# Expert-lookup phase of the PEER layer: reordering of the PSUM-to-SBUF token copies, their buffers and the waits around them

A Trainium2 kernel in raw Bass, reviewed for correctness before it was run.

## The reference

~~~python
import math
import jax, jax.numpy as jnp
from jax import lax
import numpy as np
D_MODEL = 2048
BATCH = 1
SEQ = 256
DEPTH = 1
DEC_BATCH = 8
DEC_SEQ = 4
PAST_LEN = 2048
PAGE_SIZE = 128
MIX_WIDTH = D_MODEL
MLSTM_WIDTH = MIX_WIDTH // 2
MLSTM_HEADS = 4
MLSTM_HEAD_DIM = MLSTM_WIDTH // MLSTM_HEADS
MLSTM_CHUNK = 64
SSM_WIDTH = MIX_WIDTH - MLSTM_WIDTH
SSM_GROUP = 16
SSM_GROUPS = SSM_WIDTH // SSM_GROUP
SSM_STATE = 64
PLE_DIM = 256
PEER_HEADS = 8
PEER_KEYS = 128
PEER_EXPERTS = PEER_KEYS * PEER_KEYS
PEER_TOPK = 16
PEER_KEY_DIM = 128
PEER_BLOCK = 128
EPS = 1e-6
OFF_Q = 0
OFF_K = OFF_Q + MLSTM_WIDTH
OFF_V = OFF_K + MLSTM_WIDTH
OFF_O = OFF_V + MLSTM_WIDTH
OFF_I = OFF_O + MLSTM_WIDTH
OFF_F = OFF_I + MLSTM_HEADS
OFF_U = OFF_F + MLSTM_HEADS
IN_COLS = OFF_U + SSM_WIDTH
kernel_name = 'hymba_mlstm_s5_peer_decode_step'
def rmsnorm(x, g):
    x32 = x.astype(jnp.float32)
    y = x32 * lax.rsqrt(jnp.mean(x32 * x32, axis=-1, keepdims=True) + EPS)
    return (y * g.astype(jnp.float32)).astype(x.dtype)
def mlstm_chunkwise(q, k, v, ig, lf, C0, n0, m0):
    f32 = jnp.float32
    Bt, S, H, dh = q.shape
    L = math.gcd(S, MLSTM_CHUNK)
    nc = S // L
    def to_chunks(t):
        t = t.astype(f32).reshape((Bt, nc, L, H) + t.shape[3:])
        return jnp.swapaxes(jnp.moveaxis(t, 1, 0), 2, 3)
    qc, kc, vc, igc, lfc = (to_chunks(t) for t in (q, k, v, ig, lf))
    causal = jnp.tril(jnp.ones((L, L), dtype=bool))
    def step(carry, inp):
        C, n, m = carry
        qb, kb, vb, igb, lfb = inp
        b = jnp.cumsum(lfb, axis=-1)
        dmat = jnp.where(causal, b[..., :, None] - b[..., None, :] + igb[..., None, :], -jnp.inf)
        inter = b + m[..., None]
        m_t = jnp.maximum(inter, jnp.max(dmat, axis=-1))
        w_intra = jnp.exp(dmat - m_t[..., None])
        w_inter = jnp.exp(inter - m_t)
        s = jnp.einsum('bhtd,bhsd->bhts', qb, kb) * w_intra
        num = w_inter[..., None] * jnp.einsum('bhtd,bhde->bhte', qb, C) + jnp.einsum('bhts,bhse->bhte', s, vb)
        den = w_inter * jnp.einsum('bhtd,bhd->bht', qb, n) + jnp.sum(s, axis=-1)
        hb = num / jnp.maximum(jnp.abs(den), jnp.exp(-m_t))[..., None]
        b_last = b[..., -1]
        dec = b_last[..., None] - b + igb
        m_new = jnp.maximum(b_last + m, jnp.max(dec, axis=-1))
        kw = kb * jnp.exp(dec - m_new[..., None])[..., None]
        sc = jnp.exp(b_last + m - m_new)
        C_new = sc[..., None, None] * C + jnp.einsum('bhsd,bhse->bhde', kw, vb)
        n_new = sc[..., None] * n + jnp.sum(kw, axis=-2)
        return (C_new, n_new, m_new), hb
    (C1, n1, m1), hs = lax.scan(step, (C0.astype(f32), n0.astype(f32), m0.astype(f32)),
                                (qc, kc, vc, igc, lfc))
    hs = jnp.swapaxes(jnp.moveaxis(hs, 0, 1), 2, 3).reshape(Bt, S, H, dh)
    return hs, C1, n1, m1
def _complex_affine_combine(e1, e2):
    a1r, a1i, b1r, b1i = e1
    a2r, a2i, b2r, b2i = e2
    return (a2r * a1r - a2i * a1i,
            a2r * a1i + a2i * a1r,
            a2r * b1r - a2i * b1i + b2r,
            a2r * b1i + a2i * b1r + b2i)
def s5_scan(u, A_re, A_im, B_re, B_im, C_re, C_im, Dd, log_dt, s0_re, s0_im):
    f32 = jnp.float32
    u = u.astype(f32)
    A_re, A_im, B_re, B_im, C_re, C_im, Dd, log_dt, s0_re, s0_im = (
        t.astype(f32) for t in (A_re, A_im, B_re, B_im, C_re, C_im, Dd, log_dt, s0_re, s0_im))
    dt = jnp.exp(log_dt)[:, None]
    mag = jnp.exp(dt * A_re)
    ab_re = mag * jnp.cos(dt * A_im)
    ab_im = mag * jnp.sin(dt * A_im)
    den = A_re * A_re + A_im * A_im
    xr = ab_re - 1.0
    f_re = (xr * A_re + ab_im * A_im) / den
    f_im = (ab_im * A_re - xr * A_im) / den
    Bb_re = f_re[..., None] * B_re - f_im[..., None] * B_im
    Bb_im = f_re[..., None] * B_im + f_im[..., None] * B_re
    bu_re = jnp.einsum('gpc,bsgc->bsgp', Bb_re, u)
    bu_im = jnp.einsum('gpc,bsgc->bsgp', Bb_im, u)
    bu_re = bu_re.at[:, 0].add(ab_re * s0_re - ab_im * s0_im)
    bu_im = bu_im.at[:, 0].add(ab_re * s0_im + ab_im * s0_re)
    a_re = jnp.broadcast_to(ab_re, bu_re.shape)
    a_im = jnp.broadcast_to(ab_im, bu_im.shape)
    _, _, st_re, st_im = lax.associative_scan(_complex_affine_combine, (a_re, a_im, bu_re, bu_im), axis=1)
    y = (jnp.einsum('gcp,bsgp->bsgc', C_re, st_re) - jnp.einsum('gcp,bsgp->bsgc', C_im, st_im)
         + Dd * u)
    return y, st_re[:, -1], st_im[:, -1]
def peer_ffn(c, w_q, keys, U, V):
    f32 = jnp.float32
    T, D = c.shape
    half = PEER_KEY_DIM // 2
    q = (c @ w_q).astype(f32).reshape(T, PEER_HEADS, PEER_KEY_DIM)
    kf = keys.astype(f32)
    s1 = jnp.einsum('thd,hkd->thk', q[..., :half], kf[:, 0])
    s2 = jnp.einsum('thd,hkd->thk', q[..., half:], kf[:, 1])
    v1, i1 = lax.top_k(s1, PEER_TOPK)
    v2, i2 = lax.top_k(s2, PEER_TOPK)
    cand = (v1[..., :, None] + v2[..., None, :]).reshape(T, PEER_HEADS, PEER_TOPK * PEER_TOPK)
    vs, ic = lax.top_k(cand, PEER_TOPK)
    e1 = jnp.take_along_axis(i1, ic // PEER_TOPK, axis=-1)
    e2 = jnp.take_along_axis(i2, ic % PEER_TOPK, axis=-1)
    idx = e1 * PEER_KEYS + e2
    g = jax.nn.softmax(vs, axis=-1)
    nb = -(-T // PEER_BLOCK)
    pad = nb * PEER_BLOCK - T
    cp = jnp.pad(c, ((0, pad), (0, 0))).reshape(nb, PEER_BLOCK, D)
    ip = jnp.pad(idx, ((0, pad), (0, 0), (0, 0))).reshape(nb, PEER_BLOCK, PEER_HEADS, PEER_TOPK)
    gp = jnp.pad(g, ((0, pad), (0, 0), (0, 0))).reshape(nb, PEER_BLOCK, PEER_HEADS, PEER_TOPK)
    def block(args):
        xb, ib, gb = args
        ub = jnp.take(U, ib, axis=0)
        act = jax.nn.gelu(jnp.einsum('thkd,td->thk', ub, xb).astype(f32)) * gb
        vb = jnp.take(V, ib, axis=0)
        return jnp.einsum('thk,thkd->td', act.astype(V.dtype), vb).astype(c.dtype)
    out = lax.map(block, (cp, ip, gp))
    return out.reshape(nb * PEER_BLOCK, D)[:T]
def hybrid_layer(h, p, C0, n0, m0, s0r, s0i, prm):
    f32 = jnp.float32
    Bt, S, _ = h.shape
    H, dh = MLSTM_HEADS, MLSTM_HEAD_DIM
    a = rmsnorm(h, prm['norm_mix'])
    z = a @ prm['w_in']
    q = z[..., OFF_Q:OFF_K].reshape(Bt, S, H, dh)
    k = z[..., OFF_K:OFF_V].reshape(Bt, S, H, dh) * (dh ** -0.5)
    v = z[..., OFF_V:OFF_O].reshape(Bt, S, H, dh)
    o = jax.nn.sigmoid(z[..., OFF_O:OFF_I].astype(f32))
    ig = z[..., OFF_I:OFF_F].astype(f32) + prm['b_igate'].astype(f32)
    lf = jax.nn.log_sigmoid(z[..., OFF_F:OFF_U].astype(f32) + prm['b_fgate'].astype(f32))
    u = z[..., OFF_U:].reshape(Bt, S, SSM_GROUPS, SSM_GROUP)
    hm, C1, n1, m1 = mlstm_chunkwise(q, k, v, ig, lf, C0, n0, m0)
    hm = hm * lax.rsqrt(jnp.mean(hm * hm, axis=-1, keepdims=True) + EPS)
    hm = hm.reshape(Bt, S, MLSTM_WIDTH) * prm['mlstm_norm'].astype(f32) * o
    ys, s1r, s1i = s5_scan(u, prm['ssm_A_re'], prm['ssm_A_im'], prm['ssm_B_re'], prm['ssm_B_im'],
                           prm['ssm_C_re'], prm['ssm_C_im'], prm['ssm_D'], prm['ssm_log_dt'], s0r, s0i)
    ys = jax.nn.gelu(ys.reshape(Bt, S, SSM_WIDTH))
    ys = ys * jax.nn.sigmoid(ys @ prm['w_glu'].astype(f32) + prm['b_glu'].astype(f32))
    mix = jnp.concatenate([hm, ys], axis=-1).astype(h.dtype) @ prm['w_out']
    h = h + mix
    c = rmsnorm(h, prm['norm_ffn'])
    h = h + peer_ffn(c.reshape(Bt * S, D_MODEL), prm['peer_w_q'], prm['peer_keys'],
                     prm['peer_u'], prm['peer_v']).reshape(Bt, S, D_MODEL)
    gate = jax.nn.sigmoid((rmsnorm(h, prm['norm_ple']) @ prm['w_ple_gate']).astype(f32))
    e = (p @ prm['w_ple_proj']).astype(f32)
    h = h + (e * gate).astype(h.dtype)
    return h, (C1, n1, m1, s1r, s1i)
def setup_inputs(seed: int = 0) -> dict:
    key = jax.random.key(seed)
    ks = jax.random.split(key, 40)
    f32 = jnp.float32
    L = DEPTH
    G, P = SSM_GROUPS, SSM_STATE
    def nrm(i, shape, scale):
        return jax.random.normal(ks[i], shape, f32) * scale
    return {
        'x_prompt': nrm(0, (BATCH, SEQ, D_MODEL), 1.0),
        'x_sample': nrm(1, (DEC_BATCH, DEC_SEQ, D_MODEL), 1.0),
        'state_mlstm_C': nrm(2, (L, DEC_BATCH, MLSTM_HEADS, MLSTM_HEAD_DIM, MLSTM_HEAD_DIM), 0.02),
        'state_mlstm_n': nrm(3, (L, DEC_BATCH, MLSTM_HEADS, MLSTM_HEAD_DIM), 0.1),
        'state_mlstm_m': nrm(4, (L, DEC_BATCH, MLSTM_HEADS), 1.0),
        'state_ssm_re': nrm(5, (L, DEC_BATCH, G, P), 0.1),
        'state_ssm_im': nrm(6, (L, DEC_BATCH, G, P), 0.1),
        'p_prompt': nrm(7, (L, BATCH, SEQ, PLE_DIM), 1.0),
        'p_sample': nrm(8, (L, DEC_BATCH, DEC_SEQ, PLE_DIM), 1.0),
        'norm_mix': 1.0 + nrm(9, (L, D_MODEL), 0.02),
        'w_in': nrm(10, (L, D_MODEL, IN_COLS), D_MODEL ** -0.5),
        'b_igate': nrm(11, (L, MLSTM_HEADS), 0.1),
        'b_fgate': jnp.linspace(3.0, 6.0, MLSTM_HEADS, dtype=f32)[None] + nrm(12, (L, MLSTM_HEADS), 0.1),
        'mlstm_norm': 1.0 + nrm(13, (L, MLSTM_WIDTH), 0.02),
        'ssm_A_re': -0.5 + nrm(14, (L, G, P), 0.01),
        'ssm_A_im': math.pi * jnp.arange(P, dtype=f32) + nrm(15, (L, G, P), 0.01),
        'ssm_B_re': nrm(16, (L, G, P, SSM_GROUP), (2 * SSM_GROUP) ** -0.5),
        'ssm_B_im': nrm(17, (L, G, P, SSM_GROUP), (2 * SSM_GROUP) ** -0.5),
        'ssm_C_re': nrm(18, (L, G, SSM_GROUP, P), P ** -0.5),
        'ssm_C_im': nrm(19, (L, G, SSM_GROUP, P), P ** -0.5),
        'ssm_D': nrm(20, (L, G, SSM_GROUP), 1.0),
        'ssm_log_dt': jax.random.uniform(ks[21], (L, G), f32, math.log(1e-3), math.log(1e-1)),
        'w_glu': nrm(22, (L, SSM_WIDTH, SSM_WIDTH), SSM_WIDTH ** -0.5),
        'b_glu': nrm(23, (L, SSM_WIDTH), 0.02),
        'w_out': nrm(24, (L, MIX_WIDTH, D_MODEL), MIX_WIDTH ** -0.5),
        'norm_ffn': 1.0 + nrm(25, (L, D_MODEL), 0.02),
        'peer_w_q': nrm(26, (L, D_MODEL, PEER_HEADS * PEER_KEY_DIM), D_MODEL ** -0.5),
        'peer_keys': nrm(27, (L, PEER_HEADS, 2, PEER_KEYS, PEER_KEY_DIM // 2), (PEER_KEY_DIM // 2) ** -0.5),
        'peer_u': nrm(28, (L, PEER_EXPERTS, D_MODEL), D_MODEL ** -0.5),
        'peer_v': nrm(29, (L, PEER_EXPERTS, D_MODEL), PEER_HEADS ** -0.5),
        'norm_ple': 1.0 + nrm(30, (L, D_MODEL), 0.02),
        'w_ple_gate': nrm(31, (L, D_MODEL, D_MODEL), D_MODEL ** -0.5),
        'w_ple_proj': nrm(32, (L, PLE_DIM, D_MODEL), PLE_DIM ** -0.5),
        'norm_final': 1.0 + nrm(33, (D_MODEL,), 0.02),
    }
def reference(x_prompt, x_sample, state_mlstm_C, state_mlstm_n, state_mlstm_m, state_ssm_re, state_ssm_im,
              p_prompt, p_sample, norm_mix, w_in, b_igate, b_fgate, mlstm_norm, ssm_A_re, ssm_A_im,
              ssm_B_re, ssm_B_im, ssm_C_re, ssm_C_im, ssm_D, ssm_log_dt, w_glu, b_glu, w_out, norm_ffn,
              peer_w_q, peer_keys, peer_u, peer_v, norm_ple, w_ple_gate, w_ple_proj, norm_final):
    f32 = jnp.float32
    H, dh, G, P = MLSTM_HEADS, MLSTM_HEAD_DIM, SSM_GROUPS, SSM_STATE
    bp = x_prompt.shape[0]
    hp, hs = x_prompt, x_sample
    outs_p = [[] for _ in range(5)]
    outs_s = [[] for _ in range(5)]
    for l in range(DEPTH):
        prm = {
            'norm_mix': norm_mix[l], 'w_in': w_in[l], 'b_igate': b_igate[l], 'b_fgate': b_fgate[l],
            'mlstm_norm': mlstm_norm[l], 'ssm_A_re': ssm_A_re[l], 'ssm_A_im': ssm_A_im[l],
            'ssm_B_re': ssm_B_re[l], 'ssm_B_im': ssm_B_im[l], 'ssm_C_re': ssm_C_re[l], 'ssm_C_im': ssm_C_im[l],
            'ssm_D': ssm_D[l], 'ssm_log_dt': ssm_log_dt[l], 'w_glu': w_glu[l], 'b_glu': b_glu[l],
            'w_out': w_out[l], 'norm_ffn': norm_ffn[l], 'peer_w_q': peer_w_q[l], 'peer_keys': peer_keys[l],
            'peer_u': peer_u[l], 'peer_v': peer_v[l], 'norm_ple': norm_ple[l], 'w_ple_gate': w_ple_gate[l],
            'w_ple_proj': w_ple_proj[l],
        }
        hp, st_p = hybrid_layer(hp, p_prompt[l],
                                jnp.zeros((bp, H, dh, dh), f32), jnp.zeros((bp, H, dh), f32),
                                jnp.zeros((bp, H), f32), jnp.zeros((bp, G, P), f32),
                                jnp.zeros((bp, G, P), f32), prm)
        hs, st_s = hybrid_layer(hs, p_sample[l], state_mlstm_C[l], state_mlstm_n[l], state_mlstm_m[l],
                                state_ssm_re[l], state_ssm_im[l], prm)
        for j in range(5):
            outs_p[j].append(st_p[j])
            outs_s[j].append(st_s[j])
    y_prompt = rmsnorm(hp, norm_final)
    y_sample = rmsnorm(hs, norm_final)
    new_C_p, new_n_p, new_m_p, new_re_p, new_im_p = (jnp.stack(t) for t in outs_p)
    new_C_s, new_n_s, new_m_s, new_re_s, new_im_s = (jnp.stack(t) for t in outs_s)
    return (y_prompt, y_sample, new_C_p, new_n_p, new_m_p, new_re_p, new_im_p,
            new_C_s, new_n_s, new_m_s, new_re_s, new_im_s)
_drawn_inputs = setup_inputs
def setup_inputs(seed=0):
    import zlib
    import numpy as np
    out = dict(_drawn_inputs(seed))
    spreads = {}
    factors = {'mlstm_norm': 4.052,
     'ssm_A_re': 74.869,
     'b_glu': 35.349,
     'norm_ple': 198.537,
     'norm_final': 22.821,
     'ssm_C_re': 3.368,
     'ssm_C_im': 3.266,
     'norm_ffn': 3.743}
    for name, (base, spread) in spreads.items():
        noise = np.random.default_rng([zlib.crc32(name.encode()), seed]).standard_normal(out[name].shape)
        drawn = base * np.exp(spread * noise) if base else spread * noise
        out[name] = __import__('jax').numpy.asarray(drawn.astype(out[name].dtype))
    for name, factor in factors.items():
        out[name] = (out[name] * factor).astype(out[name].dtype)
    return out
~~~

## The kernel before

This version failed with a data race:

~~~text
PsumBankConflict: PSUM bank conflict (core 0): DVE READ(ps) and the earlier Activation READ(ps) both use PSUM bank 0, partitions 0-31, and nothing orders them: the earlier instruction is Activation instruction #318 and engine DVE is only synchronized with Activation instructions through #311. Two engines may not access one 2048-byte PSUM bank within the same 32-partition quadrant at the same time, reads included and whether or not their bytes overlap (here partitions 0-127 on Activation and 0-127 on DVE): the bank is one single-ported RAM per partition and the hardware does not arbitrate. On trn2 the NEFF runs to completion and NRT reports TRAINIUM_NC_ERROR_TYPE_PSUM_COLLISION (NRT_EXEC_COMPLETED_WITH_ERR, code 1004), a colliding read can return corrupted data and a colliding Activation or DVE write is mostly dropped; measured for every pairing of a PE write, an Activation read or write and a DVE read or write in one block, clean across quadrants and across banks. Order the two with a semaphore wait, or put them on different banks. (neuron-cc's scheduler fences such pairs, in a pass concourse does not run; Tile serializes the accesses to each PSUM bank.)
Prior Instruction I-6083 : ACT TensorCopy wait:S[c_done]>=12 out=[dt.float32@work_set+18000:[[36864, 128], [1, 512]]] in=[dt.float32@ps_set:[[4096, 128], [1, 512]]]  update:S[cs_copied]++1
[cut]
~~~

Parts that the change does not touch are left out, as marked.

~~~python
from contextlib import ExitStack
import itertools
import math
import concourse.bass as bass
from concourse import mybir
F32 = mybir.dt.float32
F32R = mybir.dt.float32r
U32 = mybir.dt.uint32
ALU = mybir.AluOpType
ACT = mybir.ActivationFunctionType
AX = mybir.AxisListType
P = 128
D = 2048
KD = D // P
TP, NB, NS = 256, 8, 4
TS = NB * NS
T = TP + TS
TOK = [(0, 128), (128, 128), (256, TS)]
H, DH = 4, 256
MW = H * DH
G, SP_, GC = 64, 64, 16
NJ = G * SP_ // P
CH = 16
NCH = TP // CH
PH, PK, TK = 8, 128, 16
PLE = 256
EPS = 1e-6
WB = 256
COLS_IN = 4 * MW + 2 * H + G * GC
NEG = -1.0e38
O_RE, O_IM = 0, NJ * T
O_Z = 2 * NJ * T
O_U = O_Z + 32 * T
O_MIX = O_U + 8 * T
O_EX = O_MIX + 16 * T
WORK = P * T
# ... lines 37 to 70 left out
def build(nc, ins, outs):
    ctx = ExitStack()
    with ctx:
        def sb(name, shape, dt=F32):
            base = nc.sbuf_base
            t = ctx.enter_context(nc.sbuf_tensor(name, shape, dt))
# ... lines 77 to 80 left out
        def sem(name):
            if name not in sems:
                sems[name] = ctx.enter_context(nc.semaphore(name))
# ... lines 84 to 104 left out
        banks = ctx.enter_context(nc.psum_tensor("ps", [P, 4096], F32))
# ... lines 106 to 148 left out
        BT = [wk(O_MIX, 8, P), wk(O_MIX + 1024, 8, P)]
        CT = [wk(O_MIX + 2048, 8, P), wk(O_MIX + 3072, 8, P)]
# ... lines 151 to 155 left out
        AB = ["ssm_A_re", "ssm_A_im"]
# ... lines 157 to 339 left out
        NORM_OF = {"wq": 1, "gate": 2}
        o_act = Own(None, sem("act_own"))
        def dve_s5_setup(v, o):
            R = [r32[0:NJ, q, :] for q in range(16)]
# ... lines 344 to 351 left out
            MAGIC = 1.5 * 2.0 ** 23
# ... lines 353 to 438 left out
        CMUL = 8
# ... lines 440 to 488 left out
        CR = [wk(4096 * i, NB, 2, DH) for i in range(2)]
# ... lines 490 to 492 left out
        S_ = [wk(16384 + 416 * i, 1, 416)[:, 0, :] for i in range(2)]
# ... lines 494 to 662 left out
        def act_mlstm(act, o):
# ... lines 664 to 677 left out
            def weights_of(h):
                S = S_[h % 2]
# ... lines 680 to 765 left out
                for i, (lo, hi, t0) in enumerate(((0, 256, 0), (256, 384, 128), (384, 416, TP))):
                    n = TOK[i][1]
                    o.do(v.tensor_scalar(S[0:n, lo:hi], r5[0:n, h, t0:t0 + hi - lo], cols[0:n, 4 * i + h:4 * i + h + 1],
                                         0.0, ALU.subtract, ALU.max), sem("sarg_ready") if i == 2 else None)
                qs = zT[:, 2 * h:2 * h + 2, TP:T]
                o.do(v.tensor_tensor(qn[:, 0:2, hs, :], qs, w0[:, h:h + 1, :].to_broadcast([P, 2, TS]), ALU.mult))
                for c in range(2):
                    o.do(v.tensor_tensor(qz[:, hs, c, :].rearrange("p (b r) -> p b r", r=TS + NS)[:, :, 0:NS],
                                         qs[:, c, :].rearrange("p (b s) -> p b s", s=NS),
                                         w0[:, h, :].rearrange("p (b s) -> p b s", s=NS), ALU.mult))
                o.settle()
                for c in range(2):
                    o.do(v.tensor_tensor(qn[:, 2 + c, hs, :].rearrange("p (b s) -> p b s", s=NS),
                                         qn[:, c, hs, :].rearrange("p (b s) -> p b s", s=NS), bc(n0T[:, :, h, c], NS),
                                         ALU.mult), sem("qn_ready") if c == 1 else None)
                if h >= 1:
                    v.wait_ge(sem("cn_done"), NB * h)
                o.do(v.tensor_tensor(kwm[0:TS], ktok[0:TS, 2:3, h * DH:(h + 1) * DH].to_broadcast([TS, NB, DH]),
                                     bc(bmask, DH), ALU.mult), sem("kwm_ready"))
                v.wait_ge(sem("sexp_ready"), h + 1)
                v.wait_ge(sem("sc_done"), h + 1)
                o.do(v.scalar_tensor_tensor(S[:, 0:384], ps[0][:, 0:384], DH ** -0.5, S[:, 0:384], ALU.mult, ALU.mult))
                o.do(v.scalar_tensor_tensor(S[0:TS, 384:416], ps[0][0:TS, 384:416], DH ** -0.5, S[0:TS, 384:416],
                                            ALU.mult, ALU.mult))
                o.settle()
                o.do(v.tensor_tensor(S[:, 0:128], S[:, 0:128], tri, ALU.mult))
                o.do(v.tensor_tensor(S[:, 256:384], S[:, 256:384], tri, ALU.mult))
                o.do(v.tensor_tensor(S[0:TS, 384:416], S[0:TS, 384:416], trs, ALU.mult), sem("sw_ready"))
            weights_of(0)
            scale_k(0)
            scale_k(1)
            split_mix(v, o, 8, 8, "ys_split")
            for h in range(H):
                v.wait_ge(sem("den_done"), h + 1)
                o.do(v.tensor_tensor(rs[:], ps[1][:, 0:T], r2[:, h, :], ALU.max))
                o.settle()
                o.do(v.scalar_tensor_tensor(rs[:], ps[1][:, 0:T], -1.0, rs[:], ALU.mult, ALU.max))
                o.settle()
                o.do(v.reciprocal(rs[:], rs[:]))
                o.settle()
                for e in range(2):
                    v.wait_ge(sem("num_done"), 2 * h + e + 1)
                    o.do(v.tensor_tensor(hb[:, e, :], ps[2 + e][:, 0:T], rs[:], ALU.mult), sem("hb_ready"))
                for b in range(NB):
                    v.wait_ge(sem("cn_done"), NB * h + b + 1)
                    cs = CR[h % 2][:, b].rearrange("p a b -> p (a b)")
                    o.do(v.scalar_tensor_tensor(cs, cs, w0[:, h, NS * b + NS - 1:NS * b + NS],
                                                ps[6 + b % 2][:, 0:512], ALU.mult, ALU.add), sem("cn_read"))
                o.do(v.tensor_copy(ncol[:, 0, h, :], ps[5][:, 0:2]))
                o.do(v.tensor_tensor(ntmp, n0T[:, :, h, :], bc(w0[:, h, NS - 1:TS:NS], 2), ALU.mult))
                o.settle()
                o.do(v.tensor_tensor(ncol[:, 1:9, h, :], ntmp, ps[5][:, 2:18].rearrange("p (c b) -> p b c", c=2),
                                     ALU.add), sem("nc_read"))
                if h + 1 < H:
                    weights_of(h + 1)
                else:
                    low_parts(v, o, "out", None, None, {}, only_first=True)
                v.wait_ge(sem("hss_done"), h + 1)
                o.do(v.tensor_scalar(rs[:], ps[1][:, 0:T], 1.0 / DH, EPS, ALU.mult, ALU.add), sem("hms_ready"))
                v.wait_ge(sem("hsd_ready"), h + 1)
                newton(v, o, rstd[:], rs[:], r7[:, 0, :])
                for e in range(2):
                    o.do(v.scalar_tensor_tensor(hb[:, e, :], hb[:, e, :], gv[:, 64 + 2 * h + e:65 + 2 * h + e], rstd[:],
                                                ALU.mult, ALU.mult))
                o.settle()
                v.wait_ge(sem("og_ready"), 1)
                for e in range(2):
                    o.do(v.tensor_tensor(mix[:, 2 * h + e, :], hb[:, e, :], zT[:, 24 + 2 * h + e, :], ALU.mult))
                split_mix(v, o, 2 * h, 2, "hm_ready")
        qpT = wk(0, 8, T)
        keyn = wk(2304, 16, 64)
        keyT = wk(3328, PH, PK)
        scr = [wk(4352 + 2048 * i, 16, PK) for i in range(2)] + [wk(8448, 4, PK)]
        tv = wk(9000, 4, TK)
        ti = work[:, 9064:9128].bitcast(U32).rearrange("p (a b) -> p a b", b=TK)
        tf = wk(9128, 4, TK)
        cand = wk(9192, 2, TK, TK)
        vs = wk(9704, 2, TK)
        ic = work[:, 9736:9768].bitcast(U32)
        ia = work[:, 9768:9832].bitcast(U32).rearrange("p (c r) -> p c r", c=2)
        iF = wk(9832, 2, 2 * TK)
        eq = wk(9896, 2, 2 * TK, TK)
        fs_h = alias("fs_h", work_at + 4 * 10944, KD, 4, TS)
        fs_l = alias("fs_l", work_at + 4 * 12992, KD, 4, TS)
        qS = wk(15040, PH, 4, TS)
        dense = wk(0, 2, P, P)
        X = P * TP
        NI = 2 * P + 2 * TK
        idx = work[:, X:X + NI].bitcast(U32)
        e12 = wk(X + NI, 2, NI)
        gt = wk(X + 3 * NI, 1, NI)[:, 0, :]
        val = wk(X + 4 * NI, 1, NI)[:, 0, :]
        gsum = wk(X + 5 * NI, 2, 2 * PH + 2)
        sel = wk(X + 5 * NI + 40, 1, TS)[:, 0, :]
        O_OH = X + 5 * NI + 72
        assert O_OH + 2048 <= WORK
        ohA = [wk(O_OH + 1024 * s, 4, P) for s in range(2)]
        ohB = [wk(O_OH + 1024 * s + 512, 4, P) for s in range(2)]
        far = gel[:].rearrange("p a t -> p (a t)")[:, 0:512].rearrange("p (a k) -> p a k", k=P)
        nkey = rs
        cS = low[:, KD * T:KD * T + D]
        rows = [ring[:, s // 2, 2048 * (s % 2):2048 * (s % 2) + 2048] for s in range(4)] + [low[:, KD * T + D:KD * T + 2 * D]]
        rows += [wk(27648 + D * i, 1, D)[:, 0, :] for i in range(2)]
        NR = len(rows)
        ctok = [wk(18000 + D * i, 1, D)[:, 0, :] for i in range(2)]
        prod = wk(22704, 1, D)[:, 0, :]
        srow = [rows[4], wk(O_OH, 1, D)[:, 0, :]]
        acc = cS
        cT = [banks[:, 0:D], banks[:, D:2 * D]]
        NG = 2 * P
        def on_pool(k):
            return k % 4 == 3 and 11 <= k < P + 52
        by_dve, by_pool = [0], [0]
        for k in range(NG):
            by_dve.append(by_dve[-1] + (not on_pool(k)))
            by_pool.append(by_pool[-1] + on_pool(k))
        def wait_row_read(e, k):
            if on_pool(k):
                e.wait_ge(sem("prod_ready"), by_pool[k + 1])
            else:
                e.wait_ge(sem("dot_done"), by_dve[k + 1])
        NS_ = TS
        u_rows, v_rows = ins["peer_u"][0], ins["peer_v"][0]
        v_v = v_rows.rearrange("(a b) d -> a b d", b=PK)
        vh = alias("v_high", ring_at + 16384, 2, 1024)
        vl = alias("v_low", ring_at + 16384 + 8192, 2, 1024)
        otok = wk(19700, 2, D)
        COLS = [slice(0, P), slice(P, 2 * P), slice(2 * P, NI)]
        def sp_peer(sp):
            sp.wait_ge(sem("q_used"), 4 * KD)
            sp.dma_start(keyn, ins["peer_keys"][0].rearrange("h c k d -> k (h c) d")).then_inc(sem("key_in"), 16)
            for s in range(2):
                wait_row_read(sp, NG - 1 - (NG - 1 - s) % NR)
                sp.dma_start(natural[s], v_v[:, s, :]).then_inc(sem(f"nat_row_in{s}"), 16)
            with sp.Fori(1, PK // 2) as i:
                for s in range(2):
                    sp.wait_ge(sem("vl_done"), i * 4 + (2 * s - 2))
                    sp.dma_start(natural[s], v_v[:, ds(i * 2 + s, 1), :].rearrange("a b d -> a (b d)")).then_inc(
                        sem(f"nat_row_in{s}"), 16)
        def pool_peer(pool):
            def gather(n):
                pool.wait_ge(sem("idx_ready"), n // 32 + 1)
                if n >= NR:
                    wait_row_read(pool, n - NR)
                pool.indirect_dma_start(rows[n % NR], None, u_rows,
                                        bass.IndirectOffsetOnAxis(ap=idx[:, n:n + 1], axis=0)).then_inc(
                    sem(f"g_in{n % NR}"), 16)
            def onehots(g, js):
                s, t = g % 2, 4 * g
                if g >= 2:
                    pool.wait_ge(sem("g_done"), g - 1)
                for j in js:
                    m = pool.tensor_scalar(ohA[s][:, j, :], iota[:], ex3[:, 0, t + j:t + j + 1], ex3[:, 2, t + j:t + j + 1],
                                           ALU.is_equal, ALU.mult)
                m.then_inc(sem("oh_pool"), 1)
            def products(k):
                if k < 0 or not on_pool(k):
                    return
                pool.wait_ge(sem(f"g_in{k % NR}"), 16 * (k // NR + 1))
                if by_pool[k] == 0:
                    pool.wait_ge(sem("cs_copied"), 12)
                else:
                    pool.wait_ge(sem("pool_sum"), by_pool[k])
                pool.tensor_tensor(prod, rows[k % NR], ctok[k // P], ALU.mult).then_inc(sem("prod_ready"), 1)
            for n in range(P):
                gather(n)
                products(n - 4)
            for n in range(P, NG):
                gather(n)
                products(n - 4)
                k = n - P - 52
                if k == 0:
                    pool.wait_ge(sem("ex3_copied"), 4)
                if 0 <= k < 64 and k % 2 == 0:
                    onehots(k // 2, range(4))
            pool.wait_ge(sem("ex3_copied"), 8)
            for g in range(32, 64):
                onehots(g, (2, 3))
            pool.wait_ge(sem("g_done"), 64)
            pool.wait_ge(sem("dot_done"), by_dve[NG])
            pool.wait_ge(sem("idx_ready"), 9)
            for half, table in enumerate((u_rows, v_rows)):
                for j in range(NS_):
                    if half or j >= 2:
                        pool.wait_ge(sem("s_used"), NS_ * half + j - 1)
                    pool.indirect_dma_start(srow[j % 2], None, table,
                                            bass.IndirectOffsetOnAxis(ap=idx[:, NG + j:NG + j + 1], axis=0)).then_inc(
                        sem(f"s_in{j % 2}"), 16)
        def pe_peer(pe):
            pe.wait_ge(sem("key_in"), 16)
            for g in range(2):
                for j in range(4):
                    h = 4 * g + j
                    m = pe.transpose(ps[g][:, j * P:(j + 1) * P], keyn[:, 2 * h:2 * h + 2, :].rearrange("p a b -> p (a b)"),
                                     ident[:])
                m.then_inc(sem("key_done"), 1)
            pe.wait_ge(sem("key_copied"), 2)
            pe.wait_ge(sem("tile_freed"), sum(TRIPLE["wq"]))
            for i in range(3):
                for g in range(2):
                    if i == 2:
                        pe.wait_ge(sem("ffn_copied"), 2)
                        pe.wait_ge(sem("scr_copied"), 2 * g + 2)
                    for j in range(4):
                        for c in range(2):
                            at = slice(64 * c, 64 * c + 64)
                            lhs = qpT[at, 4 * g + j, i * P:(i + 1) * P] if i < 2 else flat(qS[at, 4 * g + j])
                            m = pe.matmul(ps[(4 if i == 1 else 0) + 2 * g + c][:, j * P:(j + 1) * P], lhs,
                                          keyT[64 * c:64 * c + 64, 4 * g + j, :], start=True, stop=True)
                            if j == 3:
                                m.then_inc(sem("scr_done"), 1)
            def tokens(bank, of):
                for k in range(KD):
                    at = bank + k // 4
                    out = ps[at][:, (k % 4) * P:(k % 4 + 1) * P]
                    c_h, c_l = of(k)
                    pe.matmul(out, c_h, identr, start=True, stop=False)
                    m = pe.matmul(out, c_l, identr, start=False, stop=True)
                    if k % 4 == 3:
                        m.then_inc(sem("c_done"), 1)
            pe.wait_ge(sem("ffn_copied"), 1)
            pe.wait_ge(sem("scr_copied"), 16)
            tokens(0, lambda k: (ffn_h[:, k, 0:P], ffn_l[:, k, 0:P]))
            pe.wait_ge(sem("ffn_copied"), 4)
            tokens(4, lambda k: (flat(fs_h[:, k]), flat(fs_l[:, k])))
            pe.wait_ge(sem("cs_copied"), 4)
            tokens(4, lambda k: (ffn_h[:, k, P:2 * P], ffn_l[:, k, P:2 * P]))
            def spread(g):
                s = g % 2
                pe.wait_ge(sem("oh_pool"), g + 1)
                if g < 32:
                    pe.wait_ge(sem("oh_act"), g + 1)
                else:
                    pe.wait_ge(sem("oh_dve"), g - 31)
                if g >= 2:
                    pe.wait_ge(sem("g_copied"), g - 1)
                for j in range(4):
                    m = pe.matmul(ps[2 + s][:, j * P:(j + 1) * P], ohA[s][:, j, :], ohB[s][:, j, :], start=True, stop=True)
                m.then_inc(sem("g_done"), 1)
            for i in range(2):
                pe.wait_ge(sem("val_ready"), i + 1)
                pe.wait_ge(sem("dot_done"), by_dve[P * (i + 1)])
                for q in range(3):
                    a = e12[:, q, COLS[i]] if q < 2 else val[:, COLS[i]]
                    m = pe.transpose(ps[i][:, q * P:(q + 1) * P], a, ident[:])
                m.then_inc(sem("ex3_done"), 1)
                for g in range(32 * i, 32 * i + 32):
                    spread(g)
            pe.wait_ge(sem("g_copied"), 64)
            def tile(b, slot, first, last):
                for hf in range(2):
                    pe.wait_ge(sem("vh_done"), b * 2 + (hf + 1))
                    if hf == 0:
                        pe.wait_ge(sem("al_done"), b + 1)
                    for i in range(2):
                        a_h, a_l = (a[:, slot, i * P:(i + 1) * P] for a in (act_h, act_l))
                        for a in (a_h, a_l):
                            for c in range(2):
                                pe.matmul(ps[4 * i + 2 * hf + c], a, vh[:, hf, 512 * c:512 * c + 512],
                                          start=first and a is a_h, stop=False)
                    pe.wait_ge(sem("vl_done"), b * 2 + (hf + 1))
                    for i in range(2):
                        for c in range(2):
                            m = pe.matmul(ps[4 * i + 2 * hf + c], act_h[:, slot, i * P:(i + 1) * P],
                                          vl[:, hf, 512 * c:512 * c + 512], start=False, stop=last)
                    m.then_inc(sem("v_done"), 1)
            tile(0, 0, True, False)
            tile(1, 1, False, False)
            with pe.Fori(1, PK // 2 - 1) as i:
                tile(i * 2, 0, False, False)
                tile(i * 2 + 1, 1, False, False)
            tile(PK - 2, 0, False, False)
            tile(PK - 1, 1, False, True)
            pe.wait_ge(sem("s_used"), 2 * NS_)
            for k in range(KD):
                c = k // 4
                pe.wait_ge(sem("o_copied0"), c + 1)
                pe.wait_ge(sem("o_copied1"), c + 1)
                if k % 4 >= 2:
                    pe.wait_ge(sem("pv_added"), k - 1)
                bank = ps[c + 4 * (k % 2)]
                for i in range(2):
                    pe.transpose(bank[:, i * P:(i + 1) * P], otok[:, i, k * P:(k + 1) * P], ident[:])
                pe.matmul(bank[:, TP:T], acc[:, k * P:(k + 1) * P], sel, start=True, stop=True).then_inc(sem("turned"), 1)
        def act_peer(act, o):
            def copy_q(i, c, s):
                act.wait_ge(sem("q_used"), i * 8 + 4 * (TRIPLE["wq"][0] + c + 1))
                o.do(act.copy(work[:, ds(i * (2 * T) + c * T, T)], ps[4 + s][:, 0:T]), sem("tile_freed"))
            high_parts(act, o, "wq", copy_q, {"tile_freed": 2}, ahead=True)
            o.do(act.copy(identr, ident[:]), sem("ffn_copied"))
            act.wait_ge(sem("tile_freed"), sum(TRIPLE["wq"]))
            o.do(act.copy(qS, qpT[:, :, TP:T].unsqueeze(2).to_broadcast([P, PH, 4, TS])), sem("ffn_copied"))
            for g in range(2):
                act.wait_ge(sem("key_done"), g + 1)
                o.do(act.copy(keyT[:, 4 * g:4 * g + 4, :], ps[g][:, 0:512].rearrange("p (a b) -> p a b", b=P)),
                     sem("key_copied"))
            for i in range(2):
                for b in range(4):
                    act.wait_ge(sem("scr_done"), 4 * i + b + 1)
                    dst = scr[i].rearrange("p (h c) k -> p h c k", c=2)[:, 4 * (b // 2):4 * (b // 2) + 4, b % 2, :]
                    o.do(act.copy(dst, ps[4 * i + b][:, 0:512].rearrange("p (h k) -> p h k", k=PK)), sem("scr_copied"))
            for b in range(4):
                act.wait_ge(sem("scr_done"), 8 + b + 1)
                for r in range(2):
                    q = 2 * (b // 2) + r
                    dst = scr[2][TS * q:TS * (q + 1)].rearrange("p (h c) k -> p h c k", c=2)[:, :, b % 2, :]
                    o.do(act.copy(dst, ps[b][TS * q:TS * (q + 1), 256 * r:256 * r + 256].rearrange("p (h k) -> p h k", k=PK)),
                         sem("scr_copied"))
            for a, to in ((ffn_h, fs_h), (ffn_l, fs_l)):
                o.do(act.copy(to, a[:, :, TP:T].bitcast(F32).unsqueeze(2).to_broadcast([P, KD, 4, TS])), sem("ffn_copied"))
            for b in range(4):
                act.wait_ge(sem("c_done"), 4 + b + 1)
                o.do(act.copy(cS[:, 512 * b:512 * b + 512], ps[4 + b]), sem("cs_copied"))
            act.wait_ge(sem("c_done"), 12)
            for i in range(2):
                for b in range(4):
                    o.do(act.copy(ctok[i][:, 512 * b:512 * b + 512], ps[4 * i + b]), sem("cs_copied"))
            def sums(first, upto):
                for k in range(first, upto):
                    if on_pool(k):
                        act.wait_ge(sem("prod_ready"), by_pool[k + 1])
                        o.do(act.activation(prod, prod, ACT.Copy, accum_out=val[:, k:k + 1]), sem("pool_sum"))
            def softmax_exp(i, groups):
                act.wait_ge(sem("idx_ready"), groups)
                o.do(act.activation(gt[:, COLS[i]], gt[:, COLS[i]], ACT.Exp), sem("act_gates"))
            def values(i):
                act.wait_ge(sem("dot_done"), by_dve[P * (i + 1)])
                o.settle()
                o.do(act.activation(val[:, COLS[i]], val[:, COLS[i]], ACT.Gelu_apprx_tanh), sem("act_gates"))
                act.wait_ge(sem("ex3_done"), i + 1)
                for q in range(3):
                    o.do(act.copy(ex3[:, q, COLS[i]], ps[i][:, q * P:(q + 1) * P]), sem("ex3_copied"))
                o.do(act.mul(nkey[:, COLS[i]], ps[i][:, P:2 * P], -1.0), sem("ex3_copied"))
            def onehots(g):
                s, t = g % 2, 4 * g
                o.settle()
                for j in range(4):
                    o.do(act.activation(far[:, j, :], iota[:], ACT.Abs, bias=nkey[:, t + j:t + j + 1]))
                o.settle()
                if g >= 2:
                    act.wait_ge(sem("g_done"), g - 1)
                o.do(act.activation(ohB[s], far, ACT.Relu, scale=-1.0, bias=1.0), sem("oh_act"))
            def copy_gates(g):
                act.wait_ge(sem("g_done"), g + 1)
                o.do(act.copy(dense[:, g // 32, :, 4 * (g % 32):4 * (g % 32) + 4], ps[2 + g % 2].rearrange("p (t k) -> p k t", k=P)),
                     sem("g_copied"))
            sums(0, 64)
            softmax_exp(0, 4)
            sums(64, P)
            values(0)
            sums(P, NG)
            softmax_exp(1, 8)
            softmax_exp(2, 9)
            onehots(0)
            for g in range(32):
                if g < 31:
                    onehots(g + 1)
                copy_gates(g)
            values(1)
            for g in range(32, 64):
                copy_gates(g)
            act.wait_ge(sem("g_copied"), 64)
            o.settle()
            def gates_high(b):
                if b >= 2:
                    act.wait_ge(sem("v_done"), 2 * b - 2)
                o.do(act.copy(act_h[:, b % 2, :].rearrange("p (i t) -> p i t", t=P), dense[:, :, b, :]), sem("ah_done"))
            gates_high(0)
            for b in range(PK):
                if b == 70:
                    act.wait_ge(sem("s_used"), NS_)
                    o.do(act.activation(val[:, COLS[2]], val[:, COLS[2]], ACT.Gelu_apprx_tanh), sem("act_gates"))
                act.wait_ge(sem(f"nat_row_in{b % 2}"), 16 * (b // 2 + 2))
                for hf in range(2):
                    if b >= 1:
                        act.wait_ge(sem("v_done"), 2 * b + hf - 1)
                    o.do(act.copy(vh[:, hf, :], natural[b % 2][:, 1024 * hf:1024 * hf + 1024]), sem("vh_done"))
                    if hf == 0 and b + 1 < PK:
                        gates_high(b + 1)
            act.wait_ge(sem("v_done"), 2 * PK)
            for c in range(4):
                o.do(act.copy(otok[:, 0, 512 * c:512 * c + 512], ps[c]), sem("o_copied0"))
        def dve_peer(v, o):
            low_parts(v, o, "wq", None, None, {}, ahead=True)
            rest = iter(range(NG))
            made = [0]
            def dots(upto):
                for k in itertools.islice(rest, max(0, upto - made[0])):
                    made[0] += 1
                    if on_pool(k):
                        continue
                    v.wait_ge(sem(f"g_in{k % NR}"), 16 * (k // NR + 1))
                    if k % P == 0:
                        v.wait_ge(sem("c_done"), 4 + 8 * (k // P))
                    o.do(v.tensor_tensor_reduce(rows[k % NR], rows[k % NR], cT[k // P], 1.0, 0.0, ALU.mult, ALU.add,
                                                val[:, k:k + 1]), sem("dot_done"))
            def best16(src, m, vals, places, beside):
                for half in range(2):
                    for a in range(m):
                        o.do(v.max(vals[:, a, 8 * half:8 * half + 8], src[:, a, :]))
                        beside()
                    o.settle()
                    for a in range(m):
                        o.do(v.max_index(places[:, a, 8 * half:8 * half + 8], vals[:, a, 8 * half:8 * half + 8], src[:, a, :]))
                        if half == 0:
                            o.do(v.match_replace(src[:, a, :], vals[:, a, 0:8], src[:, a, :], -3.0e38))
                        beside()
                    o.settle()
            def pick(src, at, beside):
                best16(src, 4, tv, ti, beside)
                o.do(v.tensor_copy(tf, ti))
                t4 = tv.rearrange("p (h c) r -> p h c r", c=2)
                o.do(v.tensor_tensor(cand, bc(t4[:, :, 0, :], TK), t4[:, :, 1:2, :].to_broadcast([P, 2, TK, TK]), ALU.add))
                o.settle()
                best16(cand.rearrange("p h a b -> p h (a b)"), 2, vs, ic.rearrange("p (h r) -> p h r", r=TK), beside)
                cs = slice(at, at + 2 * TK)
                o.do(v.tensor_tensor(gt[:, cs].rearrange("p (h r) -> p h r", r=TK), vs,
                                     vs[:, :, 0:1].to_broadcast([P, 2, TK]), ALU.subtract))
                for c, (op, k) in enumerate(((ALU.logical_shift_right, 4), (ALU.bitwise_and, 15))):
                    o.do(v.tensor_scalar(ia[:, c, :], ic, k, None, op))
                o.settle()
                o.do(v.tensor_copy(iF, ia))
                o.settle()
                f4 = tf.rearrange("p (h c) r -> p h c r", c=2)
                for c in range(2):
                    o.do(v.tensor_tensor(eq[:, c], bc(iF[:, c, :], TK),
                                         iota[:, 0:TK].unsqueeze(1).to_broadcast([P, 2 * TK, TK]), ALU.is_equal))
                o.settle()
                beside()
                for c in range(2):
                    e4 = eq[:, c].rearrange("p (h r) q -> p h r q", r=TK)
                    o.do(v.tensor_tensor(e4, e4, f4[:, :, c:c + 1, :].to_broadcast([P, 2, TK, TK]), ALU.mult))
                o.settle()
                beside()
                o.do(v.tensor_reduce(e12[:, :, cs], eq, AX.X, ALU.add))
                o.settle()
                o.do(v.scalar_tensor_tensor(idx[:, cs], e12[:, 0, cs], float(PK), e12[:, 1, cs], ALU.mult, ALU.add),
                     sem("idx_ready"))
            def softmax(i):
                cs = COLS[i]
                m = (cs.stop - cs.start) // TK
                g = gt[:, cs].rearrange("p (h r) -> p h r", r=TK)
                at = slice(PH * i, PH * i + m)
                v.wait_ge(sem("act_gates"), (1, 3, 4)[i])
                o.do(v.tensor_reduce(gsum[:, 0, at], g, AX.X, ALU.add))
                o.settle()
                o.do(v.reciprocal(gsum[:, 1, at], gsum[:, 0, at]))
                o.settle()
                o.do(v.tensor_tensor(g, g, bc(gsum[:, 1, at], TK), ALU.mult))
            def gated(i):
                v.wait_ge(sem("act_gates"), (2, 5, 6)[i])
                o.settle()
                o.do(v.tensor_tensor(val[:, COLS[i]], val[:, COLS[i]], gt[:, COLS[i]], ALU.mult), sem("val_ready"))
            count = itertools.count()
            def every(n):
                def beside():
                    if next(count) % n == n - 1:
                        dots(made[0] + 1)
                return beside
            o.do(v.tensor_reduce(sel, ident[:].rearrange("p (g t) -> p t g", t=TS), AX.X, ALU.add))
            for q in range(4):
                v.wait_ge(sem("scr_copied"), 2 * (q // 2) + 2)
                pick(scr[0][:, 4 * q:4 * q + 4, :], 2 * TK * q, every(3) if q else lambda: None)
            v.wait_ge(sem("scr_copied"), 8)
            for q in range(2):
                pick(scr[1][:, 4 * q:4 * q + 4, :], P + 2 * TK * q, every(1))
            dots(P)
            softmax(0)
            for q in range(2, 4):
                dots(made[0] + 4)
                pick(scr[1][:, 4 * q:4 * q + 4, :], P + 2 * TK * q, every(2))
                if q == 2:
                    gated(0)
            v.wait_ge(sem("scr_copied"), 16)
            pick(scr[2], 2 * P, every(2))
            dots(NG - 16)
            softmax(1)
            softmax(2)
            dots(NG)
            gated(1)
            for g in range(32, 64):
                s, t = g % 2, 4 * g
                if g == 32:
                    v.wait_ge(sem("ex3_copied"), 8)
                v.wait_ge(sem("g_done"), g - 1)
                o.do(v.tensor_tensor(ohB[s], iota[:].unsqueeze(1).to_broadcast([P, 4, P]), bc(ex3[:, 1, t:t + 4], P), ALU.is_equal))
                for j in range(2):
                    o.do(v.tensor_scalar(ohA[s][:, j, :], iota[:], ex3[:, 0, t + j:t + j + 1], ex3[:, 2, t + j:t + j + 1],
                                         ALU.is_equal, ALU.mult), sem("oh_dve") if j else None)
            def sample_dot(j):
                v.wait_ge(sem(f"s_in{j % 2}"), 16 * (j // 2 + 1))
                o.do(v.tensor_tensor_reduce(srow[j % 2], srow[j % 2], cS, 1.0, 0.0, ALU.mult, ALU.add,
                                            val[:, NG + j:NG + j + 1]), sem("s_used"))
            def sample_add(j):
                v.wait_ge(sem(f"s_in{j % 2}"), 16 * (NS_ // 2 + j // 2 + 1))
                a = val[:, NG + j:NG + j + 1]
# ... lines 1262 to 1395 left out
        def _(sp):
# ... lines 1397 to 1400 left out
            at = 0
            for name, rows in (("norm_mix", 16), ("norm_ffn", 16), ("norm_ple", 16), ("norm_final", 16),
                               ("mlstm_norm", 8), ("b_glu", 8)):
                a = ins[name] if name == "norm_final" else ins[name][0]
                sp.dma_start(vrow[at:at + rows, :], a.rearrange("(r p) -> r p", p=P)).then_inc(v, 16)
                at += rows
            sp.dma_start(vrow[80:88, :], ins["ssm_D"][0].rearrange("(u r) c -> u (r c)", r=8)).then_inc(v, 16)
            sp.dma_start(gb8[0:4], ins["b_igate"].rearrange("a h -> h a")).then_inc(v, 16)
# ... lines 1409 to 1690 left out
_INS = ["x_prompt", "x_sample", "state_mlstm_C", "state_mlstm_n", "state_mlstm_m", "state_ssm_re", "state_ssm_im",
# ... lines 1692 to 1694 left out
_OUTS = [(1, TP, D), (NB, NS, D),
         (1, 1, H, DH, DH), (1, 1, H, DH), (1, 1, H), (1, 1, G, SP_), (1, 1, G, SP_),
         (1, NB, H, DH, DH), (1, NB, H, DH), (1, NB, H), (1, NB, G, SP_), (1, NB, G, SP_)]
def kernel(**inputs):
# ... lines 1699 to 1703 left out
    for name in _INS:
        a = np.ascontiguousarray(inputs[name])
        arrays[f"in_{name}"] = a
        ins[name] = nc.dram_tensor(f"in_{name}", a.shape, mybir.dt.from_np(a.dtype), kind="ExternalInput").ap()
    outs = [nc.dram_tensor(f"out_{i}", shape, F32, kind="ExternalOutput").ap() for i, shape in enumerate(_OUTS)]
# ... lines 1709 to 1712 left out
~~~

## The change

The change removes a bank conflict between the Scalar engine's copies of the token rows out of PSUM and the Vector engine's dot products, which read the same banks. Each group of four banks is now copied as soon as it is filled: the first 128 tokens, then the sample tokens, then the second 128 tokens. The dot products wait for the copies (`cs_copied`) instead of for the matmuls (`c_done`). The first token buffer moves to a region that is already free, and one gather row takes the place that becomes available, guarded by a wait on `c_done`.

~~~diff
--- before.py
+++ after.py
@@ -864,11 +864,11 @@
         far = gel[:].rearrange("p a t -> p (a t)")[:, 0:512].rearrange("p (a k) -> p a k", k=P)
         nkey = rs
         cS = low[:, KD * T:KD * T + D]
         rows = [ring[:, s // 2, 2048 * (s % 2):2048 * (s % 2) + 2048] for s in range(4)] + [low[:, KD * T + D:KD * T + 2 * D]]
-        rows += [wk(27648 + D * i, 1, D)[:, 0, :] for i in range(2)]
+        rows += [wk(27648 + D, 1, D)[:, 0, :], wk(18000 + D, 1, D)[:, 0, :]]
         NR = len(rows)
-        ctok = [wk(18000 + D * i, 1, D)[:, 0, :] for i in range(2)]
+        ctok = [wk(27648, 1, D)[:, 0, :], wk(18000, 1, D)[:, 0, :]]
         prod = wk(22704, 1, D)[:, 0, :]
         srow = [rows[4], wk(O_OH, 1, D)[:, 0, :]]
         acc = cS
         cT = [banks[:, 0:D], banks[:, D:2 * D]]
@@ -906,8 +906,10 @@
             def gather(n):
                 pool.wait_ge(sem("idx_ready"), n // 32 + 1)
                 if n >= NR:
                     wait_row_read(pool, n - NR)
+                elif n == NR - 1:
+                    pool.wait_ge(sem("c_done"), 12)
                 pool.indirect_dma_start(rows[n % NR], None, u_rows,
                                         bass.IndirectOffsetOnAxis(ap=idx[:, n:n + 1], axis=0)).then_inc(
                     sem(f"g_in{n % NR}"), 16)
             def onehots(g, js):
@@ -987,9 +989,9 @@
             pe.wait_ge(sem("scr_copied"), 16)
             tokens(0, lambda k: (ffn_h[:, k, 0:P], ffn_l[:, k, 0:P]))
             pe.wait_ge(sem("ffn_copied"), 4)
             tokens(4, lambda k: (flat(fs_h[:, k]), flat(fs_l[:, k])))
-            pe.wait_ge(sem("cs_copied"), 4)
+            pe.wait_ge(sem("cs_copied"), 8)
             tokens(4, lambda k: (ffn_h[:, k, P:2 * P], ffn_l[:, k, P:2 * P]))
             def spread(g):
                 s = g % 2
                 pe.wait_ge(sem("oh_pool"), g + 1)
@@ -1073,14 +1075,16 @@
                          sem("scr_copied"))
             for a, to in ((ffn_h, fs_h), (ffn_l, fs_l)):
                 o.do(act.copy(to, a[:, :, TP:T].bitcast(F32).unsqueeze(2).to_broadcast([P, KD, 4, TS])), sem("ffn_copied"))
             for b in range(4):
+                act.wait_ge(sem("c_done"), b + 1)
+                o.do(act.copy(ctok[0][:, 512 * b:512 * b + 512], ps[b]), sem("cs_copied"))
+            for b in range(4):
                 act.wait_ge(sem("c_done"), 4 + b + 1)
                 o.do(act.copy(cS[:, 512 * b:512 * b + 512], ps[4 + b]), sem("cs_copied"))
-            act.wait_ge(sem("c_done"), 12)
-            for i in range(2):
-                for b in range(4):
-                    o.do(act.copy(ctok[i][:, 512 * b:512 * b + 512], ps[4 * i + b]), sem("cs_copied"))
+            for b in range(4):
+                act.wait_ge(sem("c_done"), 8 + b + 1)
+                o.do(act.copy(ctok[1][:, 512 * b:512 * b + 512], ps[4 + b]), sem("cs_copied"))
             def sums(first, upto):
                 for k in range(first, upto):
                     if on_pool(k):
                         act.wait_ge(sem("prod_ready"), by_pool[k + 1])
@@ -1155,9 +1159,9 @@
                     if on_pool(k):
                         continue
                     v.wait_ge(sem(f"g_in{k % NR}"), 16 * (k // NR + 1))
                     if k % P == 0:
-                        v.wait_ge(sem("c_done"), 4 + 8 * (k // P))
+                        v.wait_ge(sem("cs_copied"), 4 + 8 * (k // P))
                     o.do(v.tensor_tensor_reduce(rows[k % NR], rows[k % NR], cT[k // P], 1.0, 0.0, ALU.mult, ALU.add,
                                                 val[:, k:k + 1]), sem("dot_done"))
             def best16(src, m, vals, places, beside):
                 for half in range(2):
~~~

## The check

The check is the build for the chip, then a run in the instruction-level simulator with its race detector on. The run must end, and the outputs must be finite and agree with the reference within bounds. The ways it can end:

A. it passes
B. a data race: two accesses to the same memory (SBUF, PSUM or DRAM) that nothing orders, a PSUM bank conflict among them
C. a semaphore race: a wait that different increments can meet, or an increment or clear that is not ordered with a wait and can change what the wait sees
D. deadlock or hang: instructions wait on each other for ever, whether the build finds the cycle, the simulator stops, or the run times out
E. NaN or inf turns up in an output or on the way
F. wrong values: finite, but they differ from the reference by more than the check allows
G. a read of memory that was never written or still holds another tile's data, or an access out of bounds
H. the build refuses the kernel: no space, an operand or instruction that the hardware rules do not allow, or a check of the builder such as low-precision accumulation
I. the chip stops the program with an error

## The review, before the run

**PSUM banks 0–7.** The Trainium skill's PSUM page says two engines may not touch one bank and quadrant at the same time, reads included.
- Scalar now copies banks 0–3 (`cs_copied` 1–4), then 4–7 into `cS` (5–8), then 4–7 into `ctok[1]` (9–12).
- Vector waits for 4 at k=0 and 12 at k=128. Neither k is a Pool product, so the `continue` skips neither wait.
- PE refills banks 4–7 only after `cs_copied` 8. Its later writes to banks 0–3 follow `dot_done >= by_dve[128]`.
- The reported conflict is closed.

**Semaphores.** `c_done` (12, PE only) and `cs_copied` (12, Scalar only) each have one in-order producer. The new waits are reachable. Gather 6 needs `c_done` 12, which needs `cs_copied` 8, and that chain contains no Vector work.

**Buffers.**
- `ctok[0]` takes 27648..29696, `rows[5]` 29696..31744, `ctok[1]` 18000..20048 and `rows[6]` 20048..22096. These are disjoint from each other and from `prod` at 22704.
- All lie in the second half of `dense`, which is written only from g=32, after every dot and product.
- The new `c_done` wait on `rows[6]` suggests that `ffn_h` lies in this area; its definition is not shown.
- `ctok[1]` piece b is now written after `c_done` 9+b, while PE still reads later k. With stride 288 per k, a base at or above about 17232 is safe, because the reads stay ahead of the writes. A base near 16064 would race.

**Pool products, the least trusted place.** There is one `prod` buffer, so `products(k)` waits `pool_sum >= by_pool[k]`. Scalar runs `sums(64, P)`, `values(0)`, then `sums(P, NG)`.
- Pool k's are 11, 15, …, 127 (30 of them), then 131, 135, and so on to 179.
- `products(131)` needs 30 sums and runs at n=135.
- `products(135)`, at n=139, needs 31 sums. The 31st is the sum of k=131, which comes after `values(0)`. Gathers 0..139 are issued by then; gather 140 is not.
- `values(0)` waits `ex3_done` 1. PE gives that only after `val_ready` 1, which comes from `gated(0)` on Vector.
- `gated(0)` follows the q=2 `pick`. Before it Vector runs `dots(P)`, then `dots(made[0] + 4)` (k=128..131), then that pick with `every(2)`.
- A pick calls `beside` 16 + 8 + 2 = 26 times, so 13 more k's are consumed: 132..144.
- k=135 and 139 are skipped as Pool's, but k=140 waits `g_in0 >= 16 * 21`. Gather 140 is the 21st on slot 0.

The cycle closes:
- Vector at k=140 waits for Pool's gather 140.
- Pool at `products(135)` waits for Scalar's sum of k=131.
- Scalar in `values(0)` waits for PE's `ex3_done`.
- PE waits for Vector's `val_ready`.

Nothing in the change touches this cycle. The earlier run stopped at its PSUM conflict among the first dots and could not have exposed it.

**Earlier points in the same chain are clear.** `softmax_exp(0, 4)` needs four picks, which consume only 26 k's. The 30 sums before `values(0)` need gathers through 131, which need `idx_ready` 5; that is given before `dots(P)`. The later limit also holds: 175 k's precede `idx_ready` 9, and Pool starts one-hots only at n=180.

**Numerics and shapes.** The same values are copied in the same sizes. `tensor_tensor_reduce` has one PSUM tensor input. `cS` is complete before `sample_dot`, because Vector has passed `cs_copied` 12.

Chances: A 7%, B 15%, C 2%, D 69%, E 1%, F 3%, G 1%, H 1%, I 1%.

Forecast: D.

## The result

The version deadlocked.

~~~text
DeadlockException: Deadlock detected!
simulate(): machine quiescent with 21 timeline(s) still parked — deadlock:
  core 0 I-11560: parked on DeviceAcquire { device: Engine { engine: DVE, component: WAIT_STAGE }, role: OTHER, parts: DeviceParts { mask: 65535, mode: 0 } }
  core 0 I-1190: parked on SemWait { wait: SyncWait { sync_type: semaphore, id: 150, ant_name: Some("pool_sum"), wait_mode: sem_ge_imm, wait_value: Some(31), wait_reg: None }, receive_overhead_ns: 35 }
  core 0 I-1192: parked on DeviceAcquire { device: Engine { engine: Pool, component: WAIT_STAGE }, role: OTHER, parts: DeviceParts { mask: 65535, mode: 0 } }
  core 0 I-307: parked on SemWait { wait: SyncWait { sync_type: semaphore, id: 129, ant_name: Some("dot_done"), wait_mode: sem_ge_imm, wait_value: Some(210), wait_reg: None }, receive_overhead_ns: 0 }
  core 0 I-4204: parked on SemWait { wait: SyncWait { sync_type: semaphore, id: 219, ant_name: Some("val_ready"), wait_mode: sem_ge_imm, wait_value: Some(1), wait_reg: None }, receive_overhead_ns: 12 }
  core 0 I-6170: parked on SemWait { wait: SyncWait { sync_type: semaphore, id: 220, ant_name: Some("ex3_done"), wait_mode: sem_ge_imm, wait_value: Some(1), wait_reg: None }, receive_overhead_ns: 8 }
  core 0 I-6171: parked on DeviceAcquire { device: Engine { engine: Activation, component: WAIT_STAGE }, role: OTHER, parts: DeviceParts { mask: 65535, mode: 0 } }
  core 0 I-6172: parked on DeviceAcquire { device: Engine { engine: Activation, component: WAIT_STAGE }, role: OTHER, parts: DeviceParts { mask: 65535, mode: 0 } }
  core 0 I-6173: parked on DeviceAcquire { device: Engine { engine: Activation, component: WAIT_STAGE }, role: OTHER, parts: DeviceParts { mask: 65535, mode: 0 } }
  core 0 I-6175: parked on DeviceAcquire { device: Engine { engine: Activation, component: WAIT_STAGE }, role: OTHER, parts: DeviceParts { mask: 65535, mode: 0 } }
  core 0 I-6177: parked on DeviceAcquire { device: Engine { engine: Activation, component: WAIT_STAGE }, role: OTHER, parts: DeviceParts { mask: 65535, mode: 0 } }
  core 0 I-6179: parked on DeviceAcquire { device: Engine { engine: Activation, component: WAIT_STAGE }, role: OTHER, parts: DeviceParts { mask: 65535, mode: 0 } }
  core 0 I-6181: parked on DeviceAcquire { device: Engine { engine: Activation, component: WAIT_STAGE }, role: OTHER, parts: DeviceParts { mask: 65535, mode: 0 } }
  core 0 I-6183: parked on DeviceAcquire { device: Engine { engine: Activation, component: ISSUE_QUEUE }, role: OTHER, parts: DeviceParts { mask: 65535, mode: 0 } }
[cut]
~~~

## The repair

A later version passed the same check. Against the failing version:

~~~diff
--- before.py
+++ after.py
@@ -868,19 +868,19 @@
         rows += [wk(27648 + D, 1, D)[:, 0, :], wk(18000 + D, 1, D)[:, 0, :]]
         NR = len(rows)
         ctok = [wk(27648, 1, D)[:, 0, :], wk(18000, 1, D)[:, 0, :]]
         prod = wk(22704, 1, D)[:, 0, :]
         srow = [rows[4], wk(O_OH, 1, D)[:, 0, :]]
         acc = cS
         cT = [banks[:, 0:D], banks[:, D:2 * D]]
         NG = 2 * P
         def on_pool(k):
-            return k % 4 == 3 and 11 <= k < P + 52
+            return k % 4 == 3 and 11 <= k < P + 48
         by_dve, by_pool = [0], [0]
         for k in range(NG):
             by_dve.append(by_dve[-1] + (not on_pool(k)))
             by_pool.append(by_pool[-1] + on_pool(k))
         def wait_row_read(e, k):
             if on_pool(k):
                 e.wait_ge(sem("prod_ready"), by_pool[k + 1])
             else:
                 e.wait_ge(sem("dot_done"), by_dve[k + 1])
@@ -1086,22 +1086,23 @@
                 o.do(act.copy(ctok[1][:, 512 * b:512 * b + 512], ps[4 + b]), sem("cs_copied"))
             def sums(first, upto):
                 for k in range(first, upto):
                     if on_pool(k):
                         act.wait_ge(sem("prod_ready"), by_pool[k + 1])
                         o.do(act.activation(prod, prod, ACT.Copy, accum_out=val[:, k:k + 1]), sem("pool_sum"))
             def softmax_exp(i, groups):
                 act.wait_ge(sem("idx_ready"), groups)
                 o.do(act.activation(gt[:, COLS[i]], gt[:, COLS[i]], ACT.Exp), sem("act_gates"))
-            def values(i):
+            def gelu(i):
                 act.wait_ge(sem("dot_done"), by_dve[P * (i + 1)])
                 o.settle()
                 o.do(act.activation(val[:, COLS[i]], val[:, COLS[i]], ACT.Gelu_apprx_tanh), sem("act_gates"))
+            def tables(i):
                 act.wait_ge(sem("ex3_done"), i + 1)
                 for q in range(3):
                     o.do(act.copy(ex3[:, q, COLS[i]], ps[i][:, q * P:(q + 1) * P]), sem("ex3_copied"))
                 o.do(act.mul(nkey[:, COLS[i]], ps[i][:, P:2 * P], -1.0), sem("ex3_copied"))
             def onehots(g):
                 s, t = g % 2, 4 * g
                 o.settle()
                 for j in range(4):
                     o.do(act.activation(far[:, j, :], iota[:], ACT.Abs, bias=nkey[:, t + j:t + j + 1]))
@@ -1110,28 +1111,30 @@
                     act.wait_ge(sem("g_done"), g - 1)
                 o.do(act.activation(ohB[s], far, ACT.Relu, scale=-1.0, bias=1.0), sem("oh_act"))
             def copy_gates(g):
                 act.wait_ge(sem("g_done"), g + 1)
                 o.do(act.copy(dense[:, g // 32, :, 4 * (g % 32):4 * (g % 32) + 4], ps[2 + g % 2].rearrange("p (t k) -> p k t", k=P)),
                      sem("g_copied"))
             sums(0, 64)
             softmax_exp(0, 4)
             sums(64, P)
-            values(0)
+            gelu(0)
             sums(P, NG)
+            tables(0)
             softmax_exp(1, 8)
             softmax_exp(2, 9)
             onehots(0)
             for g in range(32):
                 if g < 31:
                     onehots(g + 1)
                 copy_gates(g)
-            values(1)
+            gelu(1)
+            tables(1)
             for g in range(32, 64):
                 copy_gates(g)
             act.wait_ge(sem("g_copied"), 64)
             o.settle()
             def gates_high(b):
                 if b >= 2:
                     act.wait_ge(sem("v_done"), 2 * b - 2)
                 o.do(act.copy(act_h[:, b % 2, :].rearrange("p (i t) -> p i t", t=P), dense[:, :, b, :]), sem("ah_done"))
             gates_high(0)
~~~

## Which parts matter

Each of these was run through the same check:

- only the part of the repair at lines 877 to 877 (from `return k % 4 == 3 and 11 <= k < P + 52`) of the failing version: deadlocked, as before
- only the part of the repair at lines 1099 to 1099 (from `act.wait_ge(sem("ex3_done"), i + 1)`) of the failing version: deadlocked, as before
- the repair without its part at lines 877 to 877 (from `return k % 4 == 3 and 11 <= k < P + 52`) of the failing version: deadlocked, as before

## Why

The deadlock is a four-engine cycle around `values(0)` on Scalar. It follows from program order and counts, not from timing.

**Counts.** `on_pool(k)` selects 11, 15, …, 127, which is 30 values, and then 131, 135, … up to 179, which makes 43 in all. Pool has one `prod` buffer, so `products(k)` waits for `pool_sum` to reach `by_pool[k]`. For k=135 that is 31, the value in the tool's line (`pool_sum`, `Some(31)`).

**Code order on each engine.**
- Scalar: `sums(64, P)` brings `pool_sum` to 30. Then comes `values(0)`, which contains `act.wait_ge(sem("ex3_done"), i + 1)`. Only after it comes `sums(P, NG)`, whose first sum, for k=131, is the 31st.
- Pool: at n=139 it issues `gather(139)` and then `products(135)`. `gather(140)` comes after that.
- Vector: `dots(P)`, `dots(made[0] + 4)` (k=128 to 131), and then the q=2 `pick` with `every(2)`. That pick makes 26 `beside` calls, so 13 more k's are taken, 132 to 144. `gated(0)` stands after that pick.
- PE: `ex3_done` follows its wait on `val_ready`, which `gated(0)` increments.

**The cycle.**
- Vector, inside the pick at k=140, waits for `gather(140)`. Pool holds it, blocked earlier at `products(135)`.
- Pool waits for the sum of k=131. Scalar holds it behind `ex3_done`.
- Scalar waits for PE.
- PE waits for `val_ready`, which Vector gives only after the pick.

The tool prints three of these waits: `pool_sum` 31, `val_ready` 1 and `ex3_done` 1. In the part of the message that is printed, Vector shows only as parked on `WAIT_STAGE`; its `g_in0` wait is counted, not printed. `dot_done` 210 fits `sp_peer` (253 − 43 = 210), a bystander.

The change touches none of these lines. The earlier run stopped at a Vector read that was not yet ordered after an Activation copy that precedes every sum. Vector had therefore not passed `softmax(0)`, and k=140 was not reached.

**The repair.** Splitting `values` and moving `tables(0)` below `sums(P, NG)` keeps `gelu(0)`'s `act_gates` increment for `gated(0)` where it was, and lets Scalar go on to sum k=131 and later without waiting for `ex3_done`. This breaks the cycle, but creates a second one under the old bound:
- Pool at n=180 waits `ex3_copied` 4, and `products(179)` comes later, at n=183.
- Scalar must sum k=179 (`prod_ready` 43) before `tables(0)`, which gives `ex3_copied`.

With `P + 48` the last Pool product is k=175, issued at n=179, before that wait.

**The part runs.** The bound alone deadlocks, so the reordering is needed. The repair without the bound deadlocks, so the bound is needed. The run of line 1099 alone seems to insert only `def tables(i):` with no call, which would drop the `ex3` copies, so it says little about the reordering. `gelu(1)` followed by `tables(1)` keeps the old order and only follows the split.

Together the two parts cure the cycle; no check is silenced. Where the three part runs stopped is not shown, so the second cycle comes from the code, supported by the third run.

## On a chip

The same program would hang on a chip, because each engine runs its own stream and these waits cannot be met at any speed. The Trainium skill's "Debugging Trainium Hangs" names an unsatisfiable set of semaphore waits as a kernel-level cause, and the run would end in the execution timeout. This rests on that page and the code; nothing shown ran on a chip.

## The review in hindsight

The review was right in letter and in cause. The deciding step was to count the work interleaved into the q=2 `pick`: 26 `beside` calls, 13 k's, so Vector reaches k=140 before `gated(0)`. It then set that against Pool's position at `products(135)`. Its predicted wait, the 31st sum, is the `pool_sum` value the tool printed, and `ex3_done` and `val_ready` match too.

It also saw that the change does not touch the cycle and that the earlier run had stopped too soon to show it. The one race it left open was over the unshown base of `ffn_h` beside `ctok[1]`. The repair keeps those buffers and passes with the race detector on, which closes that doubt as far as this check goes. No real flaw stands out.

## What to carry to other kernels

When a run stops at an early fault, nothing after that point has been tested, so a fix for it calls for tracing the later waits too. Where one engine interleaves a counted amount of work into another routine, count how far it gets before its next signal and compare that with what the other engines have issued by then. When a wait is moved past a loop to break a cycle, check that no trip of the loop depends on something behind the moved signal: here the reordering without the new bound still deadlocked.
